# A change to a kernel

A Trainium2 kernel in Tile for eight cores. Each change is traced through the code before it is run; then its result is given, and at the end why.

## The reference

~~~python
import math
import jax, jax.numpy as jnp
from jax import lax
import numpy as np
D_MODEL = 1024
BATCH = 1
SEQ = 1024
DEPTH = 2
GRID_W = 64
N_HEADS = 16
N_KV_HEADS = 4
HEAD_DIM = D_MODEL // N_HEADS
GROUP = N_HEADS // N_KV_HEADS
Q_BLOCK = 128
ROPE_THETA = 10000.0
ATTN_QKV = N_HEADS * HEAD_DIM + 2 * N_KV_HEADS * HEAD_DIM
GLA_HEADS = 4
GLA_DK = D_MODEL // 2 // GLA_HEADS
GLA_DV = D_MODEL // GLA_HEADS
GLA_QK = GLA_HEADS * GLA_DK
GLA_V = GLA_HEADS * GLA_DV
GATE_RANK = 16
GATE_TAU = 16.0
GLA_CHUNK = 64
GLA_IN = 2 * GLA_QK + 2 * GLA_V + 2 * GATE_RANK
D_FF = 4 * D_MODEL
N_MIXERS = 2
N_ATTN = (DEPTH + 1) // 2
N_GLA = DEPTH // 2
EPS = 1e-6
kernel_name = 'hybrid_gqa_axialrope_bigla_sqrelu'
def rmsnorm(x, g):
    x32 = x.astype(jnp.float32)
    y = x32 * lax.rsqrt(jnp.mean(x32 * x32, axis=-1, keepdims=True) + EPS)
    return (y * g.astype(jnp.float32)).astype(x.dtype)
def rope_angles(pos, dim):
    inv = ROPE_THETA ** (-jnp.arange(0, dim, 2, dtype=jnp.float32) / dim)
    ang = pos.astype(jnp.float32)[:, None] * inv[None, :]
    return jnp.cos(ang), jnp.sin(ang)
def apply_rot(x, cos, sin):
    half = x.shape[-1] // 2
    x32 = x.astype(jnp.float32)
    x1, x2 = x32[..., :half], x32[..., half:]
    c = cos[None, :, None, :]
    s = sin[None, :, None, :]
    return jnp.concatenate([x1 * c - x2 * s, x2 * c + x1 * s], axis=-1).astype(x.dtype)
def axial_rope(x, rope):
    cr, sr, cc, sc = rope
    half = HEAD_DIM // 2
    return jnp.concatenate([apply_rot(x[..., :half], cr, sr), apply_rot(x[..., half:], cc, sc)], axis=-1)
def attention_mixer(h, w_qkv, q_g, k_g, w_o, rope):
    B, S, _ = h.shape
    qkv = h @ w_qkv
    q, k, v = jnp.split(qkv, [N_HEADS * HEAD_DIM, (N_HEADS + N_KV_HEADS) * HEAD_DIM], axis=-1)
    q = rmsnorm(q.reshape(B, S, N_HEADS, HEAD_DIM), q_g)
    k = rmsnorm(k.reshape(B, S, N_KV_HEADS, HEAD_DIM), k_g)
    v = v.reshape(B, S, N_KV_HEADS, HEAD_DIM)
    q = axial_rope(q, rope)
    k = axial_rope(k, rope)
    n_blk = S // Q_BLOCK
    qb = jnp.moveaxis(q.reshape(B, n_blk, Q_BLOCK, N_KV_HEADS, GROUP, HEAD_DIM), 1, 0)
    scale = 1.0 / math.sqrt(HEAD_DIM)
    def block(qblk):
        s = jnp.einsum('bqhgd,bkhd->bhgqk', qblk, k, preferred_element_type=jnp.float32) * scale
        p = jax.nn.softmax(s, axis=-1).astype(v.dtype)
        return jnp.einsum('bhgqk,bkhd->bqhgd', p, v)
    o = lax.map(block, qb)
    o = jnp.moveaxis(o, 0, 1).reshape(B, S, N_HEADS * HEAD_DIM)
    return o @ w_o
def gla_chunked(q, k, v, logg):
    B, S, H, DK = q.shape
    DV = v.shape[-1]
    N = S // GLA_CHUNK
    to_c = lambda t: t.reshape(B, N, GLA_CHUNK, H, t.shape[-1]).transpose(0, 3, 1, 2, 4)
    q, k, v, logg = to_c(q), to_c(k), to_c(v), to_c(logg)
    b = jnp.cumsum(logg, axis=3)
    qe = q * jnp.exp(b)
    ke = k * jnp.exp(-b)
    mask = jnp.tril(jnp.ones((GLA_CHUNK, GLA_CHUNK), dtype=bool))
    a = jnp.einsum('bhncd,bhnjd->bhncj', qe, ke)
    a = jnp.where(mask, a, 0.0)
    o_intra = jnp.einsum('bhncj,bhnjv->bhncv', a, v)
    b_last = b[..., -1:, :]
    kd = k * jnp.exp(b_last - b)
    chunk_kv = jnp.einsum('bhncd,bhncv->bhndv', kd, v)
    decay = jnp.exp(b_last[..., 0, :])
    def step(state, inp):
        dec, ckv = inp
        return dec[..., None] * state + ckv, state
    init = jnp.zeros((B, H, DK, DV), jnp.float32)
    _, s_before = lax.scan(step, init, (jnp.moveaxis(decay, 2, 0), jnp.moveaxis(chunk_kv, 2, 0)))
    s_before = jnp.moveaxis(s_before, 0, 2)
    o = o_intra + jnp.einsum('bhncd,bhndv->bhncv', qe, s_before)
    return o.transpose(0, 2, 3, 1, 4).reshape(B, S, H, DV)
def gla_mixer(h, w_in, w_gate_up, b_gate, out_g, w_o):
    B, S, _ = h.shape
    f32 = jnp.float32
    proj = h @ w_in
    q, k, v, r, z = jnp.split(proj, [GLA_QK, 2 * GLA_QK, 2 * GLA_QK + GLA_V, 2 * GLA_QK + 2 * GLA_V], axis=-1)
    q = q.astype(f32).reshape(B, S, GLA_HEADS, GLA_DK) * (GLA_DK ** -0.5)
    k = k.astype(f32).reshape(B, S, GLA_HEADS, GLA_DK)
    v = v.astype(f32).reshape(B, S, GLA_HEADS, GLA_DV)
    z = z.astype(f32).reshape(B, S, 2, GATE_RANK)
    logit = jnp.einsum('bsir,ire->bsie', z, w_gate_up.astype(f32)) + b_gate.astype(f32)
    logg = (jax.nn.log_sigmoid(logit) / GATE_TAU).reshape(B, S, 2, GLA_HEADS, GLA_DK)
    o_f = gla_chunked(q, k, v, logg[:, :, 0])
    flip = lambda t: jnp.flip(t, axis=1)
    o_b = flip(gla_chunked(flip(q), flip(k), flip(v), flip(logg[:, :, 1])))
    o = rmsnorm(o_f + o_b, out_g).reshape(B, S, GLA_V)
    o = o * jax.nn.silu(r.astype(f32))
    return o.astype(h.dtype) @ w_o
def sq_relu_mlp(h, w_in, w_out):
    return jnp.square(jax.nn.relu(h @ w_in)) @ w_out
def setup_float32(seed: int = 0) -> dict:
    key = jax.random.key(0)
    ks = jax.random.split(key, 16)
    nrm = lambda k, shape, fan_in: jax.random.normal(k, shape, jnp.float32) * (fan_in ** -0.5)
    gain = lambda k, shape: 1.0 + 0.05 * jax.random.normal(k, shape, jnp.float32)
    return {
        'x': jax.random.normal(ks[0], (BATCH, SEQ, D_MODEL), jnp.float32),
        'norm_mix': gain(ks[1], (DEPTH, D_MODEL)),
        'norm_mlp': gain(ks[2], (DEPTH, D_MODEL)),
        'attn_w_qkv': nrm(ks[3], (N_ATTN, D_MODEL, ATTN_QKV), D_MODEL),
        'attn_q_norm': gain(ks[4], (N_ATTN, HEAD_DIM)),
        'attn_k_norm': gain(ks[5], (N_ATTN, HEAD_DIM)),
        'attn_w_o': nrm(ks[6], (N_ATTN, N_HEADS * HEAD_DIM, D_MODEL), N_HEADS * HEAD_DIM),
        'gla_w_in': nrm(ks[7], (N_GLA, D_MODEL, GLA_IN), D_MODEL),
        'gla_w_gate_up': nrm(ks[8], (N_GLA, 2, GATE_RANK, GLA_QK), GATE_RANK),
        'gla_b_gate': 0.1 * jax.random.normal(ks[9], (N_GLA, 2, GLA_QK), jnp.float32),
        'gla_out_norm': gain(ks[10], (N_GLA, GLA_DV)),
        'gla_w_o': nrm(ks[11], (N_GLA, GLA_V, D_MODEL), GLA_V),
        'mlp_w_in': nrm(ks[12], (DEPTH, D_MODEL, D_FF), D_MODEL),
        'mlp_w_out': nrm(ks[13], (DEPTH, D_FF, D_MODEL), D_FF),
        'final_norm': gain(ks[14], (D_MODEL,)),
    }
def reference_float32(x, norm_mix, norm_mlp, attn_w_qkv, attn_q_norm, attn_k_norm, attn_w_o,
              gla_w_in, gla_w_gate_up, gla_b_gate, gla_out_norm, gla_w_o,
              mlp_w_in, mlp_w_out, final_norm):
    S = x.shape[1]
    rows = S // GRID_W
    row = jnp.repeat(jnp.arange(rows, dtype=jnp.int32), GRID_W)
    col = jnp.tile(jnp.arange(GRID_W, dtype=jnp.int32), rows)
    cr, sr = rope_angles(row, HEAD_DIM // 2)
    cc, sc = rope_angles(col, HEAD_DIM // 2)
    rope = (cr, sr, cc, sc)
    h = x
    for i in range(DEPTH):
        j = i // N_MIXERS
        hn = rmsnorm(h, norm_mix[i])
        if i % N_MIXERS == 0:
            h = h + attention_mixer(hn, attn_w_qkv[j], attn_q_norm[j], attn_k_norm[j], attn_w_o[j], rope)
        else:
            h = h + gla_mixer(hn, gla_w_in[j], gla_w_gate_up[j], gla_b_gate[j], gla_out_norm[j], gla_w_o[j])
        h = h + sq_relu_mlp(rmsnorm(h, norm_mlp[i]), mlp_w_in[i], mlp_w_out[i])
    return rmsnorm(h, final_norm)
_drawn_inputs = setup_float32
def setup_float32(seed=0):
    import zlib
    import numpy as np
    out = dict(_drawn_inputs(seed))
    spreads = {}
    factors = {'attn_q_norm': 8.0, 'attn_k_norm': 8.0, 'gla_b_gate': 3.001, 'gla_out_norm': 2.938}
    for name, (base, spread) in spreads.items():
        noise = np.random.default_rng([zlib.crc32(name.encode()), seed]).standard_normal(out[name].shape)
        drawn = base * np.exp(spread * noise) if base else spread * noise
        out[name] = __import__('jax').numpy.asarray(drawn.astype(out[name].dtype))
    for name, factor in factors.items():
        out[name] = (out[name] * factor).astype(out[name].dtype)
    return out
def setup_inputs():
    return {k: jnp.asarray(v).astype(jnp.bfloat16) for k, v in setup_float32(0).items()}
def reference(**inputs):
    out = reference_float32(**{k: v.astype(jnp.float32) for k, v in inputs.items()})
    return jax.tree.map(lambda v: v.astype(jnp.bfloat16), out)
~~~

## The kernel

This version passes the check below. Parts that the changes do not touch are left out, as marked.

~~~python
import numpy as np
import ml_dtypes
from concourse import mybir, bass
from concourse.libnrt import PhysicalAddress, get_dma_mask_from_physical, logical_to_physical_core_id
AF = mybir.ActivationFunctionType
OP = mybir.AluOpType
AX = mybir.AxisListType
F32 = mybir.dt.float32
BF = mybir.dt.bfloat16
F16 = mybir.dt.float16
GROUPS = [list(range(8))]
EPS = 1e-6
NBF = ml_dtypes.bfloat16
def input_shard_spec():
    return {"x": (None, ("core_a", "core_b", "hbm"), None)}
def _peers(arm):
    me = arm.logical % 8
    base = arm.logical - me
    out = []
    for r in range(8):
        ph = logical_to_physical_core_id(base + r, arm.node_id_4, trn_type="TRN2")
        out.append((r, PhysicalAddress.from_phys(ph), get_dma_mask_from_physical(arm.pa.phys, ph)))
    return me, out
def _tables():
    t = {}
    eye = np.eye(128, dtype=np.float32)
    perm = np.zeros((128, 128), np.float32)
    sgn = np.zeros(128, np.float32)
    for d in range(128):
        e = d + 16 if (d % 32) < 16 else d - 16
        perm[e, d] = 1.0
        sgn[d] = -1.0 if (d % 32) < 16 else 1.0
    blk = np.zeros((128, 128), np.float32)
    blk[:64, :64] = 1 / 64
    blk[64:, 64:] = 1 / 64
    inv = (np.float32(10000.0) ** (-np.arange(0, 32, 2, dtype=np.float32) / np.float32(32))).astype(np.float32)
    rope = np.zeros((8, 128, 256), np.float32)
    d = np.arange(128)
    isrow = (d % 64) < 32
    for c in range(8):
        pos = c * 128 + np.arange(128)
        p = np.where(isrow[:, None], (pos // 64)[None, :], (pos % 64)[None, :]).astype(np.float32)
        ang = (p * inv[d % 16][:, None]).astype(np.float32)
        rope[c, :, :128] = np.cos(ang)
        rope[c, :, 128:] = np.sin(ang) * sgn[:, None]
    t["rope"] = rope.reshape(1024, 256)
    e64 = np.zeros((128, 128), np.float32)
    e64[:, 64] = 1
    e0 = np.zeros((128, 128), np.float32)
    e0[:, 0] = 1
    t["c16"] = np.concatenate([eye, perm, e64, e0, eye * (-1 / 64)], axis=1).astype(np.float16)
    j = np.arange(128)[:, None]
    c = np.arange(128)[None, :]
    same = (j // 64) == (c // 64)
    s = 1 / 16
    bf_ = s * (same & (j <= c))
    kdf = s * ((j < 64) & (c < 64) & (j > c))[:, :64]
    qsf = s * (j <= c)[:, 64:]
    bb_ = s * (same & (j >= c))
    kdb = s * ((j >= 64) & (j < c))[:, 64:]
    qsb = s * (j >= c)[:, :64]
    tf = np.concatenate([bf_, kdf, qsf], axis=1)
    tb = np.concatenate([bb_, kdb, qsb], axis=1)
    tsf = s * (j > c)
    tsb = s * (j < c)
    t["cbf"] = np.concatenate(
        [eye, blk, np.full((128, 128), 1 / 1024, np.float32), tf, tb, tsf, tsb], axis=1
    ).astype(NBF)
    t["mask"] = np.concatenate([(j <= c), (j >= c)], axis=1).astype(NBF)
    m = np.zeros((8, 7, 8, 2), np.float32)
    for me in range(8):
        for sl in range(7):
            src = (me + 1 + sl) % 8
            for jj in range(8):
                if src < jj < me:
                    m[me, sl, jj, 0] = 1
                if me < jj < src:
                    m[me, sl, jj, 1] = 1
    t["segm"] = np.repeat(m.reshape(8, 1, 112), 128, axis=1).reshape(1024, 112).astype(np.float32)
    return t
def kernel(tc, ins, outs):
    nc = tc.nc
    V, S, T, G = nc.vector, nc.scalar, nc.tensor, nc.gpsimd
    out = outs[0]
    tabs = {k: nc.inline_tensor(v, name="tab_" + k) for k, v in _tables().items()}
    pid_sp = nc.sync.partition_id()
    pid_v = nc.vector.partition_id()
    wp = tc.alloc_tile_pool(name="wp", bufs=10)
    cp = tc.alloc_tile_pool(name="cp", bufs=1)
    pp = tc.alloc_tile_pool(name="pp", bufs=1, space=bass.MemoryType.PSUM)
    ppa = tc.alloc_tile_pool(name="ppa", bufs=1, space=bass.MemoryType.PSUM)
    def psA(dt=F32, shape=(128, 1024)):
        return ppa.tile(list(shape), dt, tag="A", name="psA", bufs=2)
    def psB(dt=F32, shape=(128, 512)):
        return pp.tile(list(shape), dt, tag="B", name="psB", bufs=4)
    def ct(shape, dt, name, bufs=1):
        return cp.tile(list(shape), dt, name=name, tag=name, bufs=bufs)
    wdma = []
    gate = [None]
    DEPTH = 2
    def after(i, j):
        tc.add_manual_dep(i, j.name, mybir.DependencyInfo(mybir.DependencyClass.Sync, mybir.DependencyReason.DATA),
                          reason="order")
    def behind(i, j):
        tc.add_manual_dep(i, j.name, mybir.DependencyInfo(mybir.DependencyClass.NoSync, mybir.DependencyReason.DATA),
                          reason="order")
    def load_w(src):
        t = wp.tile([128, 4096], BF, tag="w", name="w")
        a, n = src.shape[1], src.shape[2]
        v = t[:, : a * n].rearrange("p (a n) -> p a n", a=a)
        i = nc.sync.dma_start(out=v, in_=src).ins
        if len(wdma) >= DEPTH:
            after(i, wdma[-DEPTH])
        if gate[0] is not None:
            after(i, gate[0])
            gate[0] = None
        wdma.append(i)
        return v
    def bc(ap, n):
        return ap.unsqueeze(1).to_broadcast([128, n, ap.shape[-1]])
    ap_ = tc.alloc_tile_pool(name="ap", bufs=1)
    def at(shape, dt, name, bufs=1):
        return ap_.tile(list(shape), dt, name=name, tag=name, bufs=bufs)
    xin = ct([128, 1024], BF, "xin")
    nc.sync.dma_start(out=xin[:], in_=ins["x"][0])
    cbf = ct([128, 1152], BF, "cbf")
    c16 = at([128, 640], F16, "c16")
    gst = ct([16, 128], BF, "gst")
    gst2 = ct([16, 128], BF, "gst2")
    nc.scalar.dma_start(out=cbf[:, 0:128], in_=tabs["cbf"][:, 0:128])
    nc.sync.dma_start(out=gst[:, :], in_=ins["norm_mix"].rearrange("l (k p) -> (l k) p", p=128))
    S.preload_act_table_set("natural_log_exp_and_others")
    nc.scalar.dma_start(out=c16[:], in_=tabs["c16"][:, :])
    qkn = ct([2, 128], BF, "qkn")
    for i, nm in enumerate(("attn_q_norm", "attn_k_norm")):
        nc.gpsimd.dma_start(out=qkn[i:i + 1, :].rearrange("p (a d) -> p a d", a=2),
                            in_=ins[nm][:, :].unsqueeze(1).to_broadcast([1, 2, 64]))
    wqkv = ins["attn_w_qkv"][0].rearrange("(k p) n -> p k n", p=128)
    w_kv = load_w(wqkv[:, :, 1024:1536])
    nc.scalar.dma_start(out=cbf[:, 128:1152], in_=tabs["cbf"][:, 128:1152])
    nc.scalar.dma_start(out=gst2[:, :], in_=ins["norm_mlp"].rearrange("l (k p) -> (l k) p", p=128))
    rope = at([128, 256], F32, "rope")
    nc.sync.dma_start(out=rope[:], in_=tabs["rope"][bass.ds(pid_sp * 128, 128), :])
    w_q = [load_w(wqkv[:, :, t * 512:(t + 1) * 512]) for t in range(2)]
    ident = cbf[:, 0:128]
# ... lines 146 to 152 left out
    identn = c16[:, 512:640]
    epsT = ct([128, 1], F32, "epsT")
    V.memset(epsT[:], EPS)
    def rsqrt(dst, src, tmp, scale=1.0):
        S.activation(tmp, src, AF.Ln, bias=epsT[0:src.shape[0]], scale=scale)
        S.activation(dst, tmp, AF.Exp, scale=-0.5)
    def norm_bc(sq, ps, name):
        for k in range(8):
            T.matmul(ps[:, 0:128], lhsT=onesm, rhs=sq[:, k, :], start=(k == 0), stop=(k == 7))
        tmp = ct([128, 128], F32, "rtmp")
        r = ct([128, 128], F32, name)
        rsqrt(r[:], ps[:, 0:128], tmp[:])
        return r
    ss = ct([128, 4], F32, "ss")
    sqx = ct([128, 8, 128], BF, "sq")
    S.activation(sqx[:].rearrange("p k t -> p (k t)"), xin[:], AF.Square, accum_out=ss[:, 0:1])
    rsqrt(ss[:, 2:3], ss[:, 0:1], ss[:, 1:2], scale=1.0 / 1024)
    xr = at([128, 1024], F16, "xr")
    V.tensor_scalar(xr[:], xin[:], ss[:, 2:3], None, OP.mult)
    gT = ct([128, 32], F32, "gT")
    gmix = [gT[:, 0:8], gT[:, 8:16]]
    gmlp = [gT[:, 16:24], gT[:, 24:32]]
    def gain_cols(dst, src, n):
        gps = psB()
        T.matmul(gps[:, 0:n], lhsT=src, rhs=ident[0:n, 0:n], start=True, stop=True)
        V.tensor_copy(dst, gps[:, 0:n])
    gain_cols(gT[:, 0:16], gst[:, :], 16)
    xnT = at([128, 8, 128], F16, "xnT")
    for hf in range(2):
        xps = psB(F16, (128, 4, 128))
        for k in range(4):
            T.transpose(xps[:, k, :], xr[:, (hf * 4 + k) * 128:(hf * 4 + k + 1) * 128], ident16)
        V.tensor_mul(xnT[:, hf * 4:hf * 4 + 4, :], xps[:], gmix[0][:, hf * 4:hf * 4 + 4].unsqueeze(2).to_broadcast([128, 4, 128]))
    def scaled(hg, src, g):
        for k in range(8):
            G.tensor_scalar(hg[:, k, :], src[:, k, :], g[:, k:k + 1], 0.0, OP.mult, OP.add)
    def outp(acc, w2, src, k0, k1):
        if k1 < 8:
            order = [(d, k) for k in range(k0, k1) for d in range(8)]
        else:
            order = [(d, k) for d in range(8) for k in range(k0, k1)]
        for d, k in order:
            T.matmul(acc[d // 4][:, d % 4, :], lhsT=w2[d // 4][:, k, (d % 4) * 128:(d % 4 + 1) * 128], rhs=src[:, k, :],
                     start=(k == 0 and d % 4 == 0), stop=(k == 7 and d % 4 == 3))
    def residual(acc, hprev, hg, g, hname):
        xg = ct([128, 8, 128], BF, "xg")
        for k in range(8):
            V.scalar_tensor_tensor(xg[:, k, :], acc[k // 4][:, k % 4, :], g[:, k:k + 1], hg[:, k, :], OP.mult, OP.add)
        h = ct([128, 8, 128], F32, hname)
        sq = ct([128, 8, 128], BF, "sq")
        for i in range(2):
            V.tensor_add(h[:, i * 4:i * 4 + 4, :], acc[i][:], hprev[:, i * 4:i * 4 + 4, :])
            S.activation(sq[:, i * 4:i * 4 + 4, :], h[:, i * 4:i * 4 + 4, :], AF.Square)
        return xg, h, sq
# ... lines 207 to 264 left out
    gate[0] = last_mine[0]
    kvall = at([128, 8, 516], F16, "kvall")
    with tc.collective(replica_groups=GROUPS, shared_outs=[kvall[:]], sems=1) as cc:
        inc = cc.remote_dma_broadcast_einops(kvall[:], mine[:], remote_sem=cc.sems[0], repeat="R p f -> S p R f")
        cc.wait_inc(cc.sems[0], inc, acquire=[kvall[:]])
    w_qp = [at([128, 8, 512], BF, "wqp%d" % t) for t in range(2)]
    for t in range(2):
# ... lines 272 to 282 left out
    def kall(g, r0, r1):
        j = g // 2
        return kvall[:, r0:r1, j * 128:(j + 1) * 128]
# ... lines 286 to 290 left out
    def s1(g, i):
        ro = 64 if g % 2 == 0 else 0
        ps = psA()
        for hf in range(2):
            T.matmul(ps[:, hf * 512:(hf + 1) * 512], lhsT=qa[g][:, i, :], rhs=kall(g, hf * 4, hf * 4 + 4),
                     start=True, stop=True)
        V.reduce_max(mz[g % 2][:, i, ro:ro + 1], ps[:], axis=AX.X)
    def mrow(g):
        ro = 64 if g % 2 == 0 else 0
        mr = psB()
        for ii in range(4):
            T.matmul(mr[:, ii * 128:(ii + 1) * 128], lhsT=mz[g % 2][:, ii, :], rhs=identn,
                     start=True, stop=True)
        S.copy(qa[g][ro:ro + 1].rearrange("p i t -> p (i t)"), mr[ro:ro + 1, 0:512])
    pvt = {}
    def s2(g, r):
        ps = psB()
        T.matmul(ps[:], lhsT=kaug[g][:, r * 128:(r + 1) * 128], rhs=qa[g][:].rearrange("p i t -> p (i t)"),
                 start=True, stop=True)
        pt = at([128, 4, 128], F16, "pt", 4)
        S.activation(pt[:].rearrange("p a c -> p (a c)"), ps[:], AF.Exp, scale=0.125)
        return pt
    def pvm(g, r, pt):
        if r == 0:
            pvt[g] = psB(F32, (128, 4, 65))
        pv = pvt[g]
        va = kvall[:, r, 256 + g * 65:256 + (g + 1) * 65]
        for i in range(4):
            T.matmul(pv[:, i, :], lhsT=pt[:, i, :], rhs=va, start=(r == 0 and i == 0), stop=(r == 7 and i == 3))
        if r == 7:
            rec = at([128, 4], F32, "rec", 2)
            V.reciprocal(rec[:], pv[:, :, 64])
            V.tensor_mul(ot[:, g * 256:(g + 1) * 256].rearrange("p (i d) -> p i d", i=4), pv[:, :, 0:64],
                         rec[:].unsqueeze(2).to_broadcast([128, 4, 64]))
    xT = ct([128, 8, 128], BF, "xT")
    sT = ct([128, 8, 128], F16, "sT")
    hgx = ct([128, 8, 128], F32, "hg")
    def transp(dst, src, k, idn, dt):
        tp = psB(dt, (128, 2, 128))
        for kk in range(2):
            T.transpose(tp[:, kk, :], src[:, (k + kk) * 128:(k + kk + 1) * 128], idn)
        S.copy(dst[:, k:k + 2, :], tp[:])
    with tc.manual_schedule(engines={mybir.EngineType.PE}):
# ... lines 334 to 339 left out
        for n in range(16):
# ... lines 341 to 348 left out
            if n % 4 == 3 and g < 3:
                mrow(g + 1)
            if n % 4 == 1 and g >= 1:
                transp(sT, ot, 2 * (g - 1), ident16, F16)
        while pend:
            pvm(*pend.pop(0))
        ppa.release()
        ppc = tc.alloc_tile_pool(name="ppc", bufs=1, space=bass.MemoryType.PSUM, reuse_waits="tile")
        def psC(dt=F32, shape=(128, 512)):
            return ppc.tile(list(shape), dt, tag="C", name="psC", bufs=4)
        for k in (0, 2, 4, 6):
            tp = psC(BF, (128, 2, 128))
            for kk in range(2):
                T.transpose(tp[:, kk, :], xin[:, (k + kk) * 128:(k + kk + 1) * 128], ident)
            S.copy(xT[:, k:k + 2, :], tp[:])
        gain_cols(gT[:, 16:32], gst2[:, :], 16)
        scaled(hgx, xT, gmlp[0])
# ... lines 366 to 371 left out
    def mlp(layer, xg, h, sq, last):
        win = ins["mlp_w_in"][layer].rearrange("(k p) n -> p k n", p=128)
        wout = ins["mlp_w_out"][layer].rearrange("(k p) n -> p k n", p=128)
        st = {}
        pend = []
        def outb(b, wo, hh):
            acc = st["acc"]
            def one(j, d, last_mm):
                if last:
                    T.matmul(acc[d][:], lhsT=hh[:, j, :], rhs=wo[:, j, d * 512:(d + 1) * 512],
                             start=False, stop=last_mm)
                else:
                    T.matmul(acc[d // 4][:, d % 4, :], lhsT=wo[:, j, d * 128:(d + 1) * 128], rhs=hh[:, j, :],
                             start=(b == 0 and j == 0 and d % 4 == 0), stop=last_mm)
            nd = 2 if last else 8
            if b < 7:
                for j in range(4):
                    for d in range(nd):
                        one(j, d, False)
            else:
                for d in range(nd):
                    for j in range(4):
                        one(j, d, j == 3 and (last or d % 4 == 3))
        def evac(b, wo, hp):
            t = ct([128, 4, 128], BF, "mt", 2)
            V.scalar_tensor_tensor(t[:], hp[:], 0.0, bc(st["r"][:], 4), OP.max, OP.mult)
            hh = ct([128, 4, 128], BF, "mh", 3)
            S.activation(hh[:], t[:], AF.Square)
            pend.append((b, wo, hh))
        late = []
        for b in range(8):
            wi = load_w(win[:, :, b * 512:(b + 1) * 512])
            wo = load_w(wout[:, b * 4:(b + 1) * 4, :])
            hp = psB(F32, (128, 4, 128))
            if b == 0:
                for k in range(8):
                    for j in range(4):
                        T.matmul(hp[:, j, :], lhsT=wi[:, k, j * 128:(j + 1) * 128], rhs=xg[:, k, :],
                                 start=(k == 0 and j == 0), stop=(k == 7 and j == 3))
            else:
                for j in range(4):
                    for k in range(8):
                        T.matmul(hp[:, j, :], lhsT=wi[:, k, j * 128:(j + 1) * 128], rhs=xg[:, k, :],
                                 start=(k == 0), stop=(k == 7))
            if b == 0:
                late.append((b, wo, hp))
                continue
            if b == 1:
                st["r"] = norm_bc(sq, psB(), "rm")
                evac(*late.pop())
                if last:
                    hb = ct([128, 8, 128], BF, "xin")
                    G.tensor_copy(hb[:], h[:])
                evac(b, wo, hp)
                continue
            evac(b, wo, hp)
            if b == 2:
                st["acc"] = [psC(F32, (128, 4, 128)) if not last else psC() for _ in range(2)]
                if last:
                    for k in range(8):
                        T.matmul(st["acc"][k // 4][:, (k % 4) * 128:(k % 4 + 1) * 128], lhsT=hb[:, k, :], rhs=ident,
                                 start=(k % 4 == 0), stop=False)
                outb(*pend.pop(0))
            outb(*pend.pop(0))
        outb(*pend.pop(0))
        return st["acc"]
    PE_ORDER = tc.manual_schedule(engines={mybir.EngineType.PE})
    hg1 = ct([128, 8, 128], F32, "hg1")
    scaled(hg1, h1, gmix[1])
    with PE_ORDER:
        acc = mlp(0, x1, h1, sq1, False)
    gp = tc.alloc_tile_pool(name="gp", bufs=1)
    def gt(shape, dt, name, bufs=1):
        return gp.tile(list(shape), dt, name=name, tag=name, bufs=bufs)
    gw = ins["gla_w_in"][0].rearrange("(k p) n -> p k n", p=128)
    wz = gt([128, 8, 64], BF, "wz")
    G.memset(wz[:], 0.0)
    for i in range(2):
        nc.scalar.dma_start(out=wz[:, :, i * 32:i * 32 + 16], in_=gw[:, :, 3072 + i * 16:3088 + i * 16])
    wg = gt([64, 512], BF, "wg")
    for i in range(2):
        nc.scalar.dma_start(out=wg[i * 32:i * 32 + 16, :], in_=ins["gla_w_gate_up"][0, i])
        nc.scalar.dma_start(out=wg[i * 32 + 16:i * 32 + 17, :], in_=ins["gla_b_gate"][0, i:i + 1, :])
    mask = gt([128, 2, 128], BF, "mask")
    nc.scalar.dma_start(out=mask[:].rearrange("p a b -> p (a b)"), in_=tabs["mask"][:, :])
    segm = gt([128, 7, 16], F32, "segm")
    nc.sync.dma_start(out=segm[:].rearrange("p a b -> p (a b)"), in_=tabs["segm"][bass.ds(pid_sp * 128, 128), :])
    gout = gt([128, 256], BF, "gout")
    nc.scalar.dma_start(out=gout[:], in_=ins["gla_out_norm"][0:1, :].to_broadcast([128, 256]))
    gfin = gt([128, 1024], BF, "gfin")
    nc.scalar.dma_start(out=gfin[:], in_=ins["final_norm"][:].unsqueeze(0).to_broadcast([128, 1024]))
    zT = gt([64, 128], F16, "zT")
    G.memset(zT[:], 1.0)
    x2, h2, sq2 = residual(acc, h1, hg1, gmix[1], "h2")
    def proj_tok(ps, w, k0=0, k1=8):
        for k in range(k0, k1):
            T.matmul(ps, lhsT=x2[:, k, :], rhs=w[:, k, :], start=(k == 0), stop=(k == 7))
    def proj_t(w, dst, sc):
        ps = psB(F32, (128, 4, 128))
        for h in range(4):
            for k in range(8):
                T.matmul(ps[:, h, :], lhsT=w[:, k, h * 128:(h + 1) * 128], rhs=x2[:, k, :],
                         start=(k == 0), stop=(k == 7))
        V.scalar_tensor_tensor(dst[:], ps[:], sc, bc(r2[:], 4), OP.mult, OP.mult)
    w_k = load_w(gw[:, :, 512:1024])
    w_v = [load_w(gw[:, :, 1024 + t * 512:1536 + t * 512]) for t in range(2)]
    w_r = [load_w(gw[:, :, 2048 + t * 512:2560 + t * 512]) for t in range(2)]
    w_qg = load_w(gw[:, :, 0:512])
    w_go = [load_w(ins["gla_w_o"][0].rearrange("(k p) n -> p k n", p=128)[:, :, t * 512:(t + 1) * 512]) for t in range(2)]
    dE = gt([128, 2, 4, 256], F32, "dE")
    dN = gt([128, 2, 4, 128], F32, "dN")
    kE = gt([128, 2, 512], F32, "kE")
    ltot = gt([128, 2, 4], F32, "ltot")
    kseg = gt([128, 2, 512], BF, "kseg")
    lg = gt([128, 2, 512], BF, "lg")
    vb = gt([128, 1024], BF, "vb")
    st = gt([128, 2, 1024], BF, "st")
    kr = gt([128, 4, 128], F32, "kr")
    qr = gt([128, 4, 128], F32, "qr")
    rtk = gt([128, 1], F32, "rtk")
    rtkt = gt([128, 1], F32, "rtkt")
    lall = gt([128, 8, 8], F32, "lall")
    land = ct([128, 7, 1024], BF, "land")
    with tc.manual_schedule(engines={mybir.EngineType.PE}):
        zp = psB()
        kp = psB()
        for k in range(8):
            T.matmul(zp[0:64, 0:128], lhsT=wz[:, k, :], rhs=x2[:, k, :], start=(k == 0), stop=(k == 7))
            proj_tok(kp[:], w_k, k, k + 1)
        r2 = norm_bc(sq2, psC(), "r2")
        rps = psC()
        for k in range(8):
            T.matmul(rps[:, 0:1], lhsT=sq2[:, k, :], rhs=onesm[:, 0:1], start=(k == 0), stop=(k == 7))
        rsqrt(rtk[:], rps[:, 0:1], rtkt[:])
        for i in range(2):
# ... lines 507 to 519 left out
        for t in range(2):
            S.activation(vb[:, t * 512:(t + 1) * 512], vps[t][:], AF.Copy, scale=rtk[:])
        proj_t(w_qg, qr, 128 ** -0.5)
        tot = psC()
        for i in range(2):
# ... lines 525 to 527 left out
            V.scalar_tensor_tensor(kseg[:, i, :], kp[:], rtk[:], kE[:, i, :], OP.mult, OP.mult)
            c0 = 255 if i == 0 else 192
            for h in range(4):
                T.matmul(tot[:, i * 4 + h:i * 4 + h + 1], lhsT=lg[:, i, h * 128:(h + 1) * 128],
                         rhs=tmat[i][:, c0:c0 + 1], start=(i == 0 and h == 0), stop=(i == 1 and h == 3))
        V.tensor_copy(ltot[:].rearrange("p a b -> p (a b)"), tot[:, 0:8])
        hg2 = ct([128, 8, 128], F32, "hg")
        scaled(hg2, h2, gmlp[1])
        with tc.collective(replica_groups=GROUPS, shared_outs=[lall[:]], sems=1) as cc:
            inc = cc.remote_dma_broadcast_einops(lall[:], ltot[:].rearrange("p a b -> p (a b)"), remote_sem=cc.sems[0],
                                                 repeat="R p f -> S p R f")
            cc.wait_inc(cc.sems[0], inc, acquire=[lall[:]])
        rpp = [psB() for _ in range(2)]
        proj_tok(rpp[0][:], w_r[0])
        for i in range(2):
            for hp in range(2):
                sp_ = psC(F32, (128, 2, 256))
                for h in range(2):
                    hh = hp * 2 + h
                    T.matmul(sp_[:, h, :], lhsT=kseg[:, i, hh * 128:(hh + 1) * 128], rhs=vb[:, hh * 256:(hh + 1) * 256],
                             start=(h == 0), stop=(h == 1))
                f = sp_[:].rearrange("p h v -> p (h v)")
                if hp == 0:
                    V.tensor_copy(st[:, i, 0:512], f)
                else:
                    S.copy(st[:, i, 512:1024], f)
        with tc.collective(replica_groups=GROUPS, shared_outs=[land[:]], sems=1) as cc:
            for arm in tc.SwitchCoreId([mybir.EngineType.Pool]):
                me, ps = _peers(arm)
                far = ps[(me + 4) % 8][2]
                near = 0xFFFF & ~far
                pieces = {far: [], near: []}
                for dlt in (4, 5, 3, 2, 6, 1, 7):
                    r, pa, msk = ps[(me + dlt) % 8]
                    pieces[far if msk == far else near].append(
                        ([st[:, 0 if r > me else 1, :]],
                         [bass.Dst(land[:, (me - r - 1) % 8, :], rid=pa.rid, pnc=pa.pnc, write_sem=cc.sems[0].sem)]))
                cc.remote_dma_fused([bass.RemoteDMATransfer(dma_engine_mask=m, pieces=p) for m, p in pieces.items()])
            cc.wait_inc(cc.sems[0], 56, acquire=[land[:]])
        probe = gt([1, 8], BF, "probe")
        gate[0] = G.tensor_copy(probe[:], land[0:1, 6, 0:8]).ins
        proj_tok(rpp[1][:], w_r[1])
        for i in range(2):
            for hp in range(2):
                bp = psC(F32, (128, 2, 256))
                for h in range(2):
                    hh = hp * 2 + h
                    T.matmul(bp[:, h, :], lhsT=lg[:, i, hh * 128:(hh + 1) * 128], rhs=tmat[i],
                             start=(h == 0), stop=(h == 1))
                S.activation(dE[:, i, hp * 2:hp * 2 + 2], bp[:], AF.Exp)
                lastdn = S.activation(dN[:, i, hp * 2:hp * 2 + 2], bp[:, :, 0:128], AF.Exp, scale=-1.0).ins
        proj_t(w_k, kr, 1.0)
        AB = [(0, 64), (64, 128)]
        qe = gt([128, 2, 4, 128], BF, "qe")
        ke = gt([128, 2, 4, 128], BF, "ke")
        kx = gt([128, 2, 4, 128], BF, "kx")
        qs = gt([128, 8, 128], BF, "qs")
        for i in range(2):
            (a0, a1), (b0, b1) = AB if i == 0 else AB[::-1]
            V.tensor_mul(qe[:, i], qr[:], dE[:, i, :, 0:128])
            V.tensor_mul(ke[:, i], kr[:], dN[:, i])
            V.tensor_mul(kx[:, i, :, a0:a1], kr[:, :, a0:a1], dE[:, i, :, 128:192])
            S.copy(kx[:, i, :, b0:b1], ke[:, i, :, b0:b1])
            q4 = qs[:, (1 - i) * 4:(2 - i) * 4, :]
            V.tensor_mul(q4[:, :, b0:b1], qr[:, :, b0:b1], dE[:, i, :, 192:256])
            S.copy(q4[:, :, a0:a1], qe[:, i, :, a0:a1])
        wx = gt([128, 7, 4, 16], F32, "wx")
        l16 = lall[:].rearrange("p r (d h) -> p h (r d)", h=4)
        for s in range(7):
            V.tensor_mul(wx[:, s], segm[:, s, :].unsqueeze(1).to_broadcast([128, 4, 16]), l16)
        ws = gt([128, 7, 4], F32, "ws")
        V.tensor_reduce(ws[:], wx[:], axis=AX.X, op=OP.add)
        wse = gt([128, 7, 4], F32, "wse")
        wsi = S.activation(wse[:], ws[:], AF.Exp).ins
        qx = gt([128, 7, 4, 128], BF, "qx")
        for s in range(7):
            off = nc.s_assert_within((pid_v + (s + 1)) >> 3, 0, 1) * 4
            V.tensor_mul(qx[:, s], qs[:, bass.ds(off, 4), :], wse[:, s, :].unsqueeze(2).to_broadcast([128, 4, 128]))
        aT = gt([128, 4, 128], BF, "aT")
        am = [gt([128, 4, 128], BF, "am%d" % i) for i in range(2)]
        for i in range(2):
            ps = psC(F32, (128, 4, 128))
            (a0, a1), (b0, b1) = AB if i == 0 else AB[::-1]
            for h in range(4):
                T.matmul(ps[:, h, a0:a1], lhsT=ke[:, i, h, :], rhs=qe[:, i, h, a0:a1], start=(h == 0), stop=False)
                T.matmul(ps[:, h, b0:b1], lhsT=kx[:, i, h, :], rhs=qe[:, i, h, b0:b1], start=False, stop=(h == 3))
            V.tensor_mul(am[i][:], ps[:], bc(mask[:, i, :], 4))
        V.tensor_add(aT[:], am[0][:], am[1][:])
        og = gt([128, 4, 256], BF, "og")
        sil = gt([128, 1024], BF, "sil")
        for t in range(2):
            sil_i = S.activation(sil[:, t * 512:(t + 1) * 512], rpp[t][:], AF.Silu, scale=rtk[:]).ins
            behind(sil_i, wsi)
            behind(sil_i, lastdn)
        pre = S.preload_act_table_set("natural_log_exp_and_others").ins
        behind(pre, sil_i)
        V.tensor_mul(og[:], sil[:].rearrange("p (h v) -> p h v", h=4), bc(gout[:], 4))
        oss = gt([128, 4], F32, "oss")
        orr = gt([128, 4], F32, "orr")
        ort = gt([128, 4], F32, "ort")
        ob = gt([128, 1024], BF, "ob")
        sTb = ct([128, 8, 128], BF, "sT")
        def inter(hp):
            op = psB(F32, (128, 2, 256))
            for h in range(2):
                hh = hp * 2 + h
                T.matmul(op[:, h, :], lhsT=aT[:, hh, :], rhs=vb[:, hh * 256:(hh + 1) * 256], start=(h == 0), stop=False)
            for h in range(2):
                hh = hp * 2 + h
                for s in range(7):
                    T.matmul(op[:, h, :], lhsT=qx[:, s, hh, :], rhs=land[:, s, hh * 256:(hh + 1) * 256],
                             start=False, stop=(s == 6 and h == 1))
            for h in range(2):
                hh = hp * 2 + h
                osq = gt([128, 256], BF, "osq", 2)
                behind(S.activation(osq[:], op[:, h, :], AF.Square, accum_out=oss[:, hh:hh + 1]).ins, pre)
            c = slice(hp * 2, hp * 2 + 2)
            rsqrt(orr[:, c], oss[:, c], ort[:, c], scale=1.0 / 256)
            for h in range(2):
                hh = hp * 2 + h
                V.scalar_tensor_tensor(ob[:, hh * 256:(hh + 1) * 256], op[:, h, :], orr[:, hh:hh + 1], og[:, hh, :],
                                       OP.mult, OP.mult)
        inter(0)
        inter(1)
# ... lines 652 to 658 left out
    x3, h3, sq3 = residual(acc, h2, hg2, gmlp[1], "h1")
    with tc.manual_schedule(engines={mybir.EngineType.PE}):
        fin = mlp(1, x3, h3, sq3, True)
    fss = gt([128, 2], F32, "fss")
    for t in range(2):
        fsq = gt([128, 512], BF, "fsq", 2)
        S.activation(fsq[:], fin[t][:], AF.Square, accum_out=fss[:, t:t + 1])
    fs1 = gt([128, 1], F32, "fs1")
    V.tensor_add(fs1[:], fss[:, 0:1], fss[:, 1:2])
    frt = gt([128, 1], F32, "frt")
    fr = gt([128, 1], F32, "fr")
    rsqrt(fr[:], fs1[:], frt[:], scale=1.0 / 1024)
    fo = gt([128, 1024], BF, "fo")
    for t in range(2):
        V.scalar_tensor_tensor(fo[:, t * 512:(t + 1) * 512], fin[t][:], fr[:], gfin[:, t * 512:(t + 1) * 512], OP.mult, OP.mult)
    with tc.collective(replica_groups=GROUPS, shared_outs=[land[:]], sems=7) as cc:
        for arm in tc.SwitchCoreId([mybir.EngineType.Pool]):
            me, ps = _peers(arm)
            r, pa, msk = ps[0]
            if me:
                cc.remote_dma(land[:, me - 1, :], fo[:], remote_sem=cc.sems[me - 1],
                              pid=pa.pnc, routing_id=pa.rid, dma_engine_mask=msk)
            else:
                cc.wait_entry_barrier(synchronizes=[land[:]])
                for r in range(1, 8):
                    cc.wait_inc(cc.sems[r - 1], 16 if r < 4 else 8, acquire=[land[:, r - 1, :]])
    nc.sync.dma_start(out=out[0, 0:128, :], in_=fo[:])
    for r in range(1, 8):
        nc.sync.dma_start(out=out[0, r * 128:(r + 1) * 128, :], in_=land[:, r - 1, :])
    gp.release()
    ppc.release()
    pp.release()
    cp.release()
    wp.release()
~~~

## The check

Each version is built for the chip and then run in the instruction-level simulator with its race detector on. The run must end, and the outputs must be finite and agree with the reference within bounds. A version can fail by a data race, a semaphore race, a deadlock, NaN or inf, wrong values, a read of memory that it has not written, or a refusal by the build. The simulator fills memory that was never written with NaN and refuses most reads of bytes that still belong to an earlier tile. Tile gives a tile its slot at its first write; tiles of one tag take their slots in the order in which the code first writes them, while other ready work may be reordered; a deadlock over slots is found when the kernel is built. The race detector takes semaphore waits and drains, with what follows from them, as order. Queue order serves between TensorE's matmuls and transposes, except in the row-tile case below; on another engine it does not order a compute instruction's write after an earlier compute instruction's read, whatever the distance. It also counts as data races, when nothing orders them, two engines on one PSUM bank and 32-partition quadrant, reads included; two matmuls from different row tiles of one tiling mode into one bank and quadrant; and two Pool instructions in which different Q7 cores both read or both write the same 16 partitions, the cores being counted from each operand's start partition. A wait on an engine's compute instruction covers its earlier compute instructions. Most reads of SBUF or PSUM bytes last written under another tensor's name are refused, padding included.

## Change 1, to the kernel above

~~~diff
--- before.py
+++ after.py
@@ -67,16 +67,17 @@
         [eye, blk, np.full((128, 128), 1 / 1024, np.float32), tf, tb, tsf, tsb], axis=1
     ).astype(NBF)
     t["mask"] = np.concatenate([(j <= c), (j >= c)], axis=1).astype(NBF)
-    m = np.zeros((8, 7, 8, 2), np.float32)
+    m = np.zeros((8, 8, 8, 2), np.float32)
     for me in range(8):
-        for sl in range(7):
-            src = (me + 1 + sl) % 8
+        for src in range(8):
             for jj in range(8):
                 if src < jj < me:
-                    m[me, sl, jj, 0] = 1
+                    m[me, src, jj, 0] = 1
                 if me < jj < src:
-                    m[me, sl, jj, 1] = 1
-    t["segm"] = np.repeat(m.reshape(8, 1, 112), 128, axis=1).reshape(1024, 112).astype(np.float32)
+                    m[me, src, jj, 1] = 1
+    own = np.where(np.eye(8) > 0, -1e4, 0.0).astype(np.float32)
+    m = np.concatenate([m.reshape(8, 128), own], axis=1)
+    t["segm"] = np.repeat(m.reshape(8, 1, 136), 128, axis=1).reshape(1024, 136).astype(np.float32)
     return t
 def kernel(tc, ins, outs):
     nc = tc.nc
@@ -85,7 +86,8 @@
     tabs = {k: nc.inline_tensor(v, name="tab_" + k) for k, v in _tables().items()}
     pid_sp = nc.sync.partition_id()
     pid_v = nc.vector.partition_id()
-    wp = tc.alloc_tile_pool(name="wp", bufs=10)
+    pid_g = nc.gpsimd.partition_id()
+    wp = tc.alloc_tile_pool(name="wp", bufs=12)
     cp = tc.alloc_tile_pool(name="cp", bufs=1)
     pp = tc.alloc_tile_pool(name="pp", bufs=1, space=bass.MemoryType.PSUM)
     ppa = tc.alloc_tile_pool(name="ppa", bufs=1, space=bass.MemoryType.PSUM)
@@ -454,8 +456,9 @@
         nc.scalar.dma_start(out=wg[i * 32 + 16:i * 32 + 17, :], in_=ins["gla_b_gate"][0, i:i + 1, :])
     mask = gt([128, 2, 128], BF, "mask")
     nc.scalar.dma_start(out=mask[:].rearrange("p a b -> p (a b)"), in_=tabs["mask"][:, :])
-    segm = gt([128, 7, 16], F32, "segm")
-    nc.sync.dma_start(out=segm[:].rearrange("p a b -> p (a b)"), in_=tabs["segm"][bass.ds(pid_sp * 128, 128), :])
+    segt = gt([128, 136], F32, "segt")
+    segm = segt[:, 0:128].rearrange("p (a b) -> p a b", a=8)
+    nc.sync.dma_start(out=segt[:], in_=tabs["segm"][bass.ds(pid_sp * 128, 128), :])
     gout = gt([128, 256], BF, "gout")
     nc.scalar.dma_start(out=gout[:], in_=ins["gla_out_norm"][0:1, :].to_broadcast([128, 256]))
     gfin = gt([128, 1024], BF, "gfin")
@@ -491,7 +494,10 @@
     rtk = gt([128, 1], F32, "rtk")
     rtkt = gt([128, 1], F32, "rtkt")
     lall = gt([128, 8, 8], F32, "lall")
-    land = ct([128, 7, 1024], BF, "land")
+    def ring(name):
+        return wp.tile([128, 4096], BF, tag="w", name=name)
+    st8 = [ring("st8")[:].rearrange("p (r f) -> p r f", r=8) for _ in range(2)]
+    land = [ring("land")[:].rearrange("p (r f) -> p r f", r=8) for _ in range(2)]
     with tc.manual_schedule(engines={mybir.EngineType.PE}):
         zp = psB()
         kp = psB()
@@ -539,33 +545,23 @@
             cc.wait_inc(cc.sems[0], inc, acquire=[lall[:]])
         rpp = [psB() for _ in range(2)]
         proj_tok(rpp[0][:], w_r[0])
-        for i in range(2):
-            for hp in range(2):
+        for hp in range(2):
+            for i in range(2):
                 sp_ = psC(F32, (128, 2, 256))
                 for h in range(2):
                     hh = hp * 2 + h
                     T.matmul(sp_[:, h, :], lhsT=kseg[:, i, hh * 128:(hh + 1) * 128], rhs=vb[:, hh * 256:(hh + 1) * 256],
                              start=(h == 0), stop=(h == 1))
                 f = sp_[:].rearrange("p h v -> p (h v)")
-                if hp == 0:
-                    V.tensor_copy(st[:, i, 0:512], f)
-                else:
-                    S.copy(st[:, i, 512:1024], f)
-        with tc.collective(replica_groups=GROUPS, shared_outs=[land[:]], sems=1) as cc:
-            for arm in tc.SwitchCoreId([mybir.EngineType.Pool]):
-                me, ps = _peers(arm)
-                far = ps[(me + 4) % 8][2]
-                near = 0xFFFF & ~far
-                pieces = {far: [], near: []}
-                for dlt in (4, 5, 3, 2, 6, 1, 7):
-                    r, pa, msk = ps[(me + dlt) % 8]
-                    pieces[far if msk == far else near].append(
-                        ([st[:, 0 if r > me else 1, :]],
-                         [bass.Dst(land[:, (me - r - 1) % 8, :], rid=pa.rid, pnc=pa.pnc, write_sem=cc.sems[0].sem)]))
-                cc.remote_dma_fused([bass.RemoteDMATransfer(dma_engine_mask=m, pieces=p) for m, p in pieces.items()])
-            cc.wait_inc(cc.sems[0], 56, acquire=[land[:]])
-        probe = gt([1, 8], BF, "probe")
-        gate[0] = G.tensor_copy(probe[:], land[0:1, 6, 0:8]).ins
+                (V.tensor_copy if i == 0 else S.copy)(st[:, i, hp * 512:(hp + 1) * 512], f)
+            for r in range(8):
+                eng, pid = (G, pid_g) if r >= 6 else (V, pid_v)
+                d = nc.s_assert_within((pid + (8 - r)) >> 3, 0, 1)
+                eng.tensor_copy(st8[hp][:, r, :], st[:, bass.ds(d, 1), hp * 512:(hp + 1) * 512].rearrange("p a f -> p (a f)"))
+            with tc.collective(replica_groups=GROUPS, shared_outs=[land[hp]], sems=1) as cc:
+                inc = cc.remote_dma_broadcast_einops(land[hp], st8[hp], remote_sem=cc.sems[0], rearrange="R P S F -> S P R F")
+                cc.wait_inc(cc.sems[0], inc, acquire=[land[hp]])
+                gate[0] = cc.last_trigger.ins
         proj_tok(rpp[1][:], w_r[1])
         for i in range(2):
             for hp in range(2):
@@ -591,19 +587,20 @@
             q4 = qs[:, (1 - i) * 4:(2 - i) * 4, :]
             V.tensor_mul(q4[:, :, b0:b1], qr[:, :, b0:b1], dE[:, i, :, 192:256])
             S.copy(q4[:, :, a0:a1], qe[:, i, :, a0:a1])
-        wx = gt([128, 7, 4, 16], F32, "wx")
+        wx = gt([128, 8, 4, 16], F32, "wx")
         l16 = lall[:].rearrange("p r (d h) -> p h (r d)", h=4)
-        for s in range(7):
-            V.tensor_mul(wx[:, s], segm[:, s, :].unsqueeze(1).to_broadcast([128, 4, 16]), l16)
-        ws = gt([128, 7, 4], F32, "ws")
+        V.tensor_mul(wx[:], segm.unsqueeze(2).to_broadcast([128, 8, 4, 16]),
+                     l16.unsqueeze(1).to_broadcast([128, 8, 4, 16]))
+        ws = gt([128, 8, 4], F32, "ws")
         V.tensor_reduce(ws[:], wx[:], axis=AX.X, op=OP.add)
-        wse = gt([128, 7, 4], F32, "wse")
+        wse = gt([128, 8, 4], BF, "wse")
+        V.tensor_add(ws[:], ws[:], segt[:, 128:136].unsqueeze(2).to_broadcast([128, 8, 4]))
         wsi = S.activation(wse[:], ws[:], AF.Exp).ins
-        qx = gt([128, 7, 4, 128], BF, "qx")
-        for s in range(7):
-            off = nc.s_assert_within((pid_v + (s + 1)) >> 3, 0, 1) * 4
-            V.tensor_mul(qx[:, s], qs[:, bass.ds(off, 4), :], wse[:, s, :].unsqueeze(2).to_broadcast([128, 4, 128]))
-        aT = gt([128, 4, 128], BF, "aT")
+        qx = gt([128, 8, 4, 128], BF, "qx")
+        for s in range(8):
+            eng, pid = (G, pid_g) if s in (2, 5) else (V, pid_v)
+            off = nc.s_assert_within((pid + (7 - s)) >> 3, 0, 1) * -4 + 4
+            eng.tensor_mul(qx[:, s], qs[:, bass.ds(off, 4), :], wse[:, s, :].unsqueeze(2).to_broadcast([128, 4, 128]))
         am = [gt([128, 4, 128], BF, "am%d" % i) for i in range(2)]
         for i in range(2):
             ps = psC(F32, (128, 4, 128))
@@ -612,7 +609,6 @@
                 T.matmul(ps[:, h, a0:a1], lhsT=ke[:, i, h, :], rhs=qe[:, i, h, a0:a1], start=(h == 0), stop=False)
                 T.matmul(ps[:, h, b0:b1], lhsT=kx[:, i, h, :], rhs=qe[:, i, h, b0:b1], start=False, stop=(h == 3))
             V.tensor_mul(am[i][:], ps[:], bc(mask[:, i, :], 4))
-        V.tensor_add(aT[:], am[0][:], am[1][:])
         og = gt([128, 4, 256], BF, "og")
         sil = gt([128, 1024], BF, "sil")
         for t in range(2):
@@ -631,12 +627,14 @@
             op = psB(F32, (128, 2, 256))
             for h in range(2):
                 hh = hp * 2 + h
-                T.matmul(op[:, h, :], lhsT=aT[:, hh, :], rhs=vb[:, hh * 256:(hh + 1) * 256], start=(h == 0), stop=False)
+                for i in range(2):
+                    T.matmul(op[:, h, :], lhsT=am[i][:, hh, :], rhs=vb[:, hh * 256:(hh + 1) * 256],
+                             start=(h == 0 and i == 0), stop=False)
             for h in range(2):
                 hh = hp * 2 + h
-                for s in range(7):
-                    T.matmul(op[:, h, :], lhsT=qx[:, s, hh, :], rhs=land[:, s, hh * 256:(hh + 1) * 256],
-                             start=False, stop=(s == 6 and h == 1))
+                for s in range(8):
+                    T.matmul(op[:, h, :], lhsT=qx[:, s, hh, :], rhs=land[hp][:, s, h * 256:(h + 1) * 256],
+                             start=False, stop=(s == 7 and h == 1))
             for h in range(2):
                 hh = hp * 2 + h
                 osq = gt([128, 256], BF, "osq", 2)
@@ -671,20 +669,22 @@
     fo = gt([128, 1024], BF, "fo")
     for t in range(2):
         V.scalar_tensor_tensor(fo[:, t * 512:(t + 1) * 512], fin[t][:], fr[:], gfin[:, t * 512:(t + 1) * 512], OP.mult, OP.mult)
-    with tc.collective(replica_groups=GROUPS, shared_outs=[land[:]], sems=7) as cc:
+    fin8 = [ring("fin8")[:].rearrange("p (r f) -> p r f", r=4) for _ in range(2)]
+    with tc.collective(replica_groups=GROUPS, shared_outs=fin8, sems=7) as cc:
         for arm in tc.SwitchCoreId([mybir.EngineType.Pool]):
             me, ps = _peers(arm)
             r, pa, msk = ps[0]
             if me:
-                cc.remote_dma(land[:, me - 1, :], fo[:], remote_sem=cc.sems[me - 1],
+                cc.remote_dma(fin8[me // 4][:, me % 4, :], fo[:], remote_sem=cc.sems[me - 1],
                               pid=pa.pnc, routing_id=pa.rid, dma_engine_mask=msk)
             else:
-                cc.wait_entry_barrier(synchronizes=[land[:]])
+                cc.wait_entry_barrier(synchronizes=fin8)
                 for r in range(1, 8):
-                    cc.wait_inc(cc.sems[r - 1], 16 if r < 4 else 8, acquire=[land[:, r - 1, :]])
-    nc.sync.dma_start(out=out[0, 0:128, :], in_=fo[:])
-    for r in range(1, 8):
-        nc.sync.dma_start(out=out[0, r * 128:(r + 1) * 128, :], in_=land[:, r - 1, :])
+                    cc.wait_inc(cc.sems[r - 1], 16 if r < 4 else 8, acquire=[fin8[r // 4][:, r % 4, :]])
+    with tc.If(pid_sp == 0):
+        nc.sync.dma_start(out=out[0, 0:128, :], in_=fo[:])
+        for r in range(1, 8):
+            nc.sync.dma_start(out=out[0, r * 128:(r + 1) * 128, :], in_=fin8[r // 4][:, r % 4, :])
     gp.release()
     ppc.release()
     pp.release()
~~~

### Trace

1. The hunks, in order.
- `_tables`: mask `m` becomes `(8, 8, 8, 2)`, indexed by source rank; an `own` column block of -1e4 on the diagonal; `segm` table has 136 columns.
- `pid_g` added; `wp` grows from 10 to 12 slots of 8 KiB.
- `segm` tile becomes `segt` [128,136], with a view of the first 128 columns.
- `land` in `cp` removed; `ring` gives `st8` x2 and `land` x2 in tag "w".
- State exchange: the loop order is hp then i; eight copies per hp into `st8[hp]`; one broadcast per hp replaces the fused remote DMA; `probe` removed; `gate[0]` is the trigger.
- `wx`, `ws`, `wse`, `qx` go from 7 to 8; `wse` becomes BF; `off` is a new expression; `aT` removed.
- `inter`: two intra matmuls per head, eight source matmuls.
- Final gather: `fin8` x2 in tag "w"; output DMAs under `tc.If(pid_sp == 0)`.

2. Table. 8*8*2 = 128 columns plus 8 of `own` is 136, times 128 rows repeated, reshaped to (1024, 136). The DMA reads rows `pid_sp * 128` onward into `segt[:]`, all 136 columns. The view `p (a b)`, a=8, gives b=16, ordered (jj, d). `l16` is `h (r d)`, so the order agrees. `m[me, src]` is 1 in column d=0 for src < jj < me, the forward gap. For src = me both conditions are empty, the sum is 0 and `own` makes it -1e4, whose Exp is 0. The own slot therefore contributes nothing.

3. Space. +16384 bytes for `wp`, -14336 for `land`; `segt` +96, `wx` +256, `qx` +1024, `aT` -1024, `wse` about -48, `ws` +16, `probe` about -16. Growth is near 2.3 KiB. The total cannot be formed with lines left out, so the sum is skipped.

4. Slots of tag "w". Does the ring fit while the GLA block is live? Live weights are `w_k`, `w_v` x2, `w_r` x2, `w_qg`, `w_go` x2, which is 8; with `st8` x2 and `land` x2 the count is 12. In code order the first writes are `st8[0]`, `land[0]`, `st8[1]`, `land[1]`, all after the eight loads. The first `mlp(1)` load needs a thirteenth place, which is the slot of one of these loads once it is released; their readers do not depend on any `mlp(1)` load. `fin8` comes after sixteen MLP weights, whose readers have no dependence on `fin8`. No cycle shows.

5. State copies. `d = (pid + (8 - r)) >> 3`: for pid 3, r=0 gives 11>>3 = 1, r=3 gives 8>>3 = 1, r=4 gives 7>>3 = 0, r=7 gives 4>>3 = 0. The removed code sent `st[:, 0 if r > me else 1, :]`, the same choice. Range: (7+8)>>3 = 1, (0+1)>>3 = 0, inside the assertion. All eight rows of `st8[hp]` are written, r = 0..5 by VectorE and 6..7 by Pool, to disjoint bytes. `st` halves `hp*512:(hp+1)*512` for i=0 and i=1 are written by V and S before these reads. Pool touches SBUF only, so the operands are legal.

6. Broadcast. With "R P S F -> S P R F", sender R's row S arrives in receiver S at row R. Hence `land[hp][:, s, :]` holds source rank s's state for this core, 512 columns for heads 2hp and 2hp+1. `inter` reads `land[hp][:, s, h * 256:(h + 1) * 256]`, which matches. `cc.wait_inc` acquires `land[hp]` before the reads. The `gate[0]` of hp=0 is overwritten by hp=1 with no `load_w` between, which leaves only the later dependency. Its removed `probe` had no other reader.

7. Intra part. Replacing the sum by two matmuls: `start=(h == 0 and i == 0)` clears the bank once. The Trainium skill's PSUM page states that a matmul without `first_mm` overwrites where the bit is clear and adds where it is set. So h=0,i=1 adds onto h=0,i=0; h=1,i=0 overwrites clear columns, h=1,i=1 adds. The last stop is at s=6 before and s=7 now, with h=1. This is equivalent to the former `aT`.

8. `wx` in one instruction: operands broadcast to [128, 8, 4, 16]; reduced over X to [128,8,4]; `own` added over the head axis. `V.tensor_add(ws...)` precedes `wsi`. `wse` as BF rounds weights by at most about 0.4 percent, of the size of `qx` in BF already.

9. The `qs` choice. Which half belongs to which direction? `q4 = qs[:, (1 - i) * 4:(2 - i) * 4, :]` puts i=0 at 4:8 and i=1 at 0:4. i=0 is forward: its mask is `j <= c`, its total column is 255 (the last of `qsf`, all j), and `st[:, 0]` goes to r > me. The old `off = ((pid + s + 1) >> 3) * 4` had source (me+1+s)%8; with me=3, s=5 the source is 1 and off = (9>>3)*4 = 4, the forward half, correct for an earlier source.

10. The new `off = ((pid + (7 - s)) >> 3) * -4 + 4`, with s the source rank. me=3: s=0 gives 10>>3 = 1, off 0; s=2 gives 8>>3 = 1, off 0; s=3 gives 0, off 4 (weight 0); s=4 gives 6>>3 = 0, off 4; s=7 gives 3>>3 = 0, off 4. So an earlier source takes 0:4, the backward query, and a later source takes the forward one. Does anything else swap to match? `st8` (step 5) still sends the forward state from s < me, `segm` still weights the forward gap, and the `q4` line is unchanged context. The halves are exchanged for every core and every source other than its own.

11. Size. The forward query scales token c by the decay from the segment's start to c, the backward by the decay from c to its end. With log-gates averaging near -0.05 per token, a 128-token segment spans several e-folds. Tokens next to a neighbour, which should see that neighbour's state at weight near 1, see it almost at zero; those at the far end see it at nearly full weight. `rmsnorm` of the mixer output does not hide this. The error spans many tokens on all eight cores, all finite.

12. Remaining places. `fin8[me // 4][:, me % 4, :]` for me=1..7 is read at the same indices; row 0 of `fin8[0]` is neither written nor read. Waits keep 16 and 8 per `sems[r-1]`. The `If` keeps other cores from reading unwritten `fin8`. Core 0 writes all 1024 rows: `fo` and r=1..7.

13. Weighing. Slots, exchange, accumulation and gather follow through. The exchanged query half in step 10 is certain on every schedule and yields finite, wrong numbers. An earlier refusal by the build over space or slots is only possible. The forecast is a run to the end with a mismatch against the reference.

Verdict before the run: it gives wrong values (chance of passing: 4 in 100).

### Result

The version gave wrong values.

~~~text
AssertionError: relative error 2.281379e-01 > 2e-2
assert 0.22813789448205432 < 0.02
~~~

## Trying a fix

Step 10 found it: `* -4 + 4` gives every source other than the core's own the opposite query half of `qs`, hence relative error 2.281379e-01 against 2e-2. With the `q4` line unchanged, a repair must supply 4 when `s < me` and 0 when `s > me`; the state side already agrees with that.

~~~diff
--- before.py
+++ after.py
@@ -600,5 +600,5 @@
         for s in range(8):
             eng, pid = (G, pid_g) if s in (2, 5) else (V, pid_v)
-            off = nc.s_assert_within((pid + (7 - s)) >> 3, 0, 1) * -4 + 4
+            off = nc.s_assert_within((pid + (7 - s)) >> 3, 0, 1) * 4
             eng.tensor_mul(qx[:, s], qs[:, bass.ds(off, 4), :], wse[:, s, :].unsqueeze(2).to_broadcast([128, 4, 128]))
         am = [gt([128, 4, 128], BF, "am%d" % i) for i in range(2)]
~~~

With `* 4`, core 3 takes 4:8 for sources 0 to 2 and 0:4 for 4 to 7, matching `q4`, `st8` and `segm`. Its own source takes 0:4 at weight 0. The offset keeps the range 0 to 4, and no tile, count or space total changes. What remains is a second value fault hidden under 0.228, such as rounding from `wse` in BF; that is small beside the bound, so a pass is expected. Chance of passing: 94 in 100.

The patched version passed the check.

The run confirms that `* 4` cures the fault; the patched version was not run on a chip. The patch adds no order and gives up no overlap and no part of the change. Exchanging the two halves where they are filled, with `q4` as `qs[:, i * 4:(i + 1) * 4, :]` and the offset left at `* -4 + 4`, would by the printed lines also serve; it is a change of one line too, and it was not run. The pass bounds the rounding of `wse` in BF within the check's limit, and does not measure it alone.

## Why change 1 failed

The query half must belong to the same direction as the delivered state and its gap weight: forward for an earlier source, backward for a later one. The rule comes from the code alone. Before the change, `(pid_v + (s + 1)) >> 3` times 4 kept it, since that shift is 1 exactly when the ring distance wraps to an earlier source. A chip would execute the same indexing and give the same kind of wrong result (not run there).

The trace in hindsight. The decision fell in step 10, on the layout found in step 9; steps 5 and 2 showed that neither the states nor the mask had swapped to match. Step 11's "averaging near -0.05 per token" is an estimate that no printed line computes. The verdict needs only that the decay over a segment is far from 1, since without decay the two queries would be equal; the size of the error bears that out. The patched version differs only in `off`, so its pass settles the doubts over the slots of tag "w", the space that step 3 left unsummed, the two broadcasts, the intra matmuls and the `fin8` gather as far as the simulator goes.

To carry over. When a loop index changes meaning, here from ring distance to source rank, and a computed offset selects a half of a buffer, evaluate the old and the new offset for the same core and source, and compare both with the line that fills the halves.
